# A change to a kernel

A Trainium2 kernel in Tile. Each change is traced through the code before it is run; then its result is given, and at the end why.

## The inputs

From the reference program:

~~~python
D_MODEL = 1024
BATCH = 1
SEQ = 256
DEPTH = 1
N_HEADS_A = 8
HEAD_DIM = 64
WIDTH_A = N_HEADS_A * HEAD_DIM
IDX_HEADS = 8
IDX_DIM = 64
TOPK_MAX = 256
N_HEADS_B = 8
WIDTH_B = N_HEADS_B * HEAD_DIM
N_BUCKETS = 32
MAX_DISTANCE = 128
PEER_HEADS = 8
N_KEYS = 128
N_EXPERTS = N_KEYS * N_KEYS
PEER_QDIM = 256
PEER_HALF = PEER_QDIM // 2
PEER_TOPK = 16
Q_BLOCK = 128
TOK_CHUNK = 128
EPS = 1e-6
IN_SPLIT_SIZES = (WIDTH_A, WIDTH_A, WIDTH_A,
                  IDX_HEADS * IDX_DIM, IDX_DIM, IDX_HEADS,
                  WIDTH_B, WIDTH_B, WIDTH_B,
                  D_MODEL, D_MODEL)
IN_WIDTH = 3 * WIDTH_A + IDX_HEADS * IDX_DIM + IDX_DIM + IDX_HEADS + 3 * WIDTH_B + 2 * D_MODEL
kernel_name = "hybrid_dsa_stickbreak_peer_block"
_drawn_inputs = setup_inputs
def setup_inputs(seed: int = 0) -> dict:
    key = jax.random.key(seed)
    ks = jax.random.split(key, 20)
    D = D_MODEL
    nrm = jax.random.normal
    x = nrm(ks[0], (BATCH, SEQ, D), jnp.float32)
    c = nrm(ks[1], (BATCH, D), jnp.float32)
    w_ada = nrm(ks[2], (DEPTH, D, 6 * D), jnp.float32) * (0.5 * D ** -0.5)
    b_ada = nrm(ks[3], (DEPTH, 6 * D), jnp.float32) * 0.01
    norm1_g = 1.0 + 0.05 * nrm(ks[4], (DEPTH, D), jnp.float32)
    norm2_g = 1.0 + 0.05 * nrm(ks[5], (DEPTH, D), jnp.float32)
    w_in = nrm(ks[6], (DEPTH, D, IN_WIDTH), jnp.float32) * D ** -0.5
    rel_bias = nrm(ks[7], (N_BUCKETS, N_HEADS_A), jnp.float32) * 0.5
    w_proj_a = nrm(ks[8], (DEPTH, WIDTH_A, D), jnp.float32) * WIDTH_A ** -0.5
    w_proj_b = nrm(ks[9], (DEPTH, WIDTH_B, D), jnp.float32) * WIDTH_B ** -0.5
    w_out = nrm(ks[10], (DEPTH, D, D), jnp.float32) * D ** -0.5
    peer_wq = nrm(ks[11], (DEPTH, D, PEER_HEADS * PEER_QDIM), jnp.float32) * D ** -0.5
    peer_sub_keys = nrm(ks[12], (DEPTH, PEER_HEADS, 2, N_KEYS, PEER_HALF), jnp.float32) * PEER_HALF ** -0.5
    peer_u = nrm(ks[13], (DEPTH, N_EXPERTS, D), jnp.float32) * D ** -0.5
    peer_v = nrm(ks[14], (DEPTH, N_EXPERTS, D), jnp.float32) * PEER_HEADS ** -0.5
    final_g = 1.0 + 0.05 * nrm(ks[15], (D,), jnp.float32)
    return {"x": x, "c": c, "w_ada": w_ada, "b_ada": b_ada, "norm1_g": norm1_g, "norm2_g": norm2_g,
            "w_in": w_in, "rel_bias": rel_bias, "w_proj_a": w_proj_a, "w_proj_b": w_proj_b,
            "w_out": w_out, "peer_wq": peer_wq, "peer_sub_keys": peer_sub_keys, "peer_u": peer_u,
            "peer_v": peer_v, "final_g": final_g}
def setup_inputs(seed=0):
    import zlib
    import numpy as np
    out = dict(_drawn_inputs(seed))
    spreads = {}
    factors = {'b_ada': 5.488, 'norm1_g': 4.382, 'norm2_g': 4.082, 'rel_bias': 3.143}
    for name, (base, spread) in spreads.items():
        noise = np.random.default_rng([zlib.crc32(name.encode()), seed]).standard_normal(out[name].shape)
        drawn = base * np.exp(spread * noise) if base else spread * noise
        out[name] = __import__('jax').numpy.asarray(drawn.astype(out[name].dtype))
    for name, factor in factors.items():
        out[name] = (out[name] * factor).astype(out[name].dtype)
    return out
~~~

## The kernel

This version passes the check below. Parts that the changes do not touch are left out, as marked.

~~~python
import math
from contextlib import ExitStack, nullcontext
import numpy as np
import concourse.bass as bass
import concourse.tile as tile
from concourse import mybir
F32 = mybir.dt.float32
F32R = mybir.dt.float32r
F16 = mybir.dt.float16
BF = mybir.dt.bfloat16
U32 = mybir.dt.uint32
AF = mybir.ActivationFunctionType
OP = mybir.AluOpType
AX = mybir.AxisListType
PSUM = bass.MemoryType.PSUM
DRAM = bass.MemoryType.DRAM
P = 128
T = 256
D = 1024
ND = 8
EPS = 1e-6
NEG = -3.0e38
GONE = -3.3e38
MASK = -1.0e30
GS = 16384.0
N_BUCKETS = 32
IDX_SCALE = (64 ** -0.5) * (8 ** -0.5)
RAW_AHEAD = 3
SPLIT_AHEAD = 2
VEC0 = 8
TB = 8
VC = 1
KL = 3
VEC_AHEAD = 2
VQ = lambda nc: nc.sync
S0 = 48
BUD = {"topk": 2600, "gates": 2680}
LO = 1180
BQ = 2500
class Halves:
    def __init__(self, pair):
        self.pair = pair
    def __getitem__(self, key):
        return self.pair[key[1] // 4][key[:1] + (key[1] % 4,) + key[2:]]
class Stream:
    def __init__(self, tc, pools, items):
        self.tc, self.nc, self.items = tc, tc.nc, items
        self.raw, self.hi, self.lo = pools
        self.raws, self.parts = {}, {}
        self.mark, self.marka = [], []
        self.vec, self.out = None, {"mat": 0, "vec": 0}
        self.il = self.isp = self.ic = 0
        self.share, self.by_dve = True, 0
        self.behind = {}
    def load(self):
        kind, src, _ = self.items[self.il]
        if kind == "vec":
            t = self.vec.tile([P, D], F32, tag="vraw", name="vraw")
            VQ(self.nc).dma_start(t, src)
        else:
            t = self.raw.tile([P, D], F32, tag="raw", name="raw")[:, :src.shape[-1]]
            self.nc.sync.dma_start(t, src)
        self.out[kind] += 1
        self.raws[self.il] = t
        self.il += 1
    def split(self):
        nc, tc, i = self.nc, self.tc, self.isp
        kind, _, arg = self.items[i]
        limit = {"mat": RAW_AHEAD, "vec": VEC_AHEAD}
        while self.il < len(self.items) and (self.out[self.items[self.il][0]] < limit[self.items[self.il][0]]):
            self.load()
        self.out[kind] -= 1
        raw = self.raws.pop(i)
        if kind == "vec":
            with tc.issue_after(self.low) if i >= 4 * ND else nullcontext():
                arg(raw)
        else:
            n = raw.shape[-1]
            h = self.hi.tile([P, D], F32R, tag="h", name="wh")[:, :n]
            self.marka.append(nc.scalar.activation(h, raw, AF.Copy).ins)
            l = self.lo.tile([P, D], F32R, tag="l", name="wl")[:, :n]
            if arg is None:
                arg = nc.gpsimd if self.share else nc.vector
                self.by_dve += arg is nc.vector
            with tc.issue_after(self.behind[i]) if i in self.behind else nullcontext():
                ins = arg.tensor_sub(l, raw, h.bitcast(F32)).ins
            if arg is nc.vector:
                self.low = ins
            self.parts[i] = (h, l)
        self.isp += 1
    def next(self):
        while self.items[self.ic][0] == "vec":
            if self.isp <= self.ic:
                self.split()
            self.ic += 1
        i, ahead = self.ic, 0
        while self.isp < len(self.items):
            if self.isp > i and sum(1 for k in self.parts if k > i) >= SPLIT_AHEAD:
                break
            self.split()
        self.ic += 1
        return self.parts.pop(i)
def body(tc, A, out, dbg=None):
# ... lines 104 to 106 left out
    pool = lambda name, bufs, stack=enter, **k: stack(tc.tile_pool(name=name, bufs=bufs, reuse_waits="tile", **k))
    def tap(name, t):
        if dbg is not None and name in dbg:
            nc.sync.dma_start(dbg[name], t)
    cst = pool("cst", 1)
    ring = (pool("raw", RAW_AHEAD + 1), pool("hi", SPLIT_AHEAD + 1), pool("lo", SPLIT_AHEAD + 1))
    keep = pool("keep", 1)
    scr = enter(tc.tile_pool(name="scr", bufs=1, space=DRAM))
    mod = cst.tile([P, 48], F32, name="mod")
    par = cst.tile([P, 64], F32, name="par")
    def vec(j, after=None):
        def f(raw):
            vins[j] = nc.vector.tensor_tensor_reduce(raw, raw, cond, 1.0, par[:, j:j + 1], OP.mult, OP.add,
                                                     accum_out=mod[:, j:j + 1]).ins
            if after and rstd:
                after()
        return ("vec", A["ada"][j], f)
    V = nc.vector
    rstd, vins, hins, xins, yins = [], {}, [], [], []
    items = []
    for dt in range(ND):
        items += [vec(dt), vec(8 + dt, (lambda d: lambda: make_hn(d))(dt))]
        items += [("mat", A["w1"][dt, h], V) for h in range(2)]
    late = [vec(j) for j in range(16, 48)]
    k = 0
    for nm, n in (("w2", 29), ("wpa", 4), ("wpb", 4), ("wout", 8), ("wq", 16)):
        for i in range(n):
            items.append(("mat", A[nm][i], None if nm == "wq" and i > 2 else V))
            k += 1
            while late and (32 - len(late)) * (45 - VEC0) < 32 * (k - VEC0):
                items.append(late.pop(0))
    assert not late
    for kind in "uv":
        for i in range(P):
            items.append(("mat", A[kind][i], V if kind == "v" else None))
    S = Stream(tc, ring, items)
    ident = cst.tile([P, P], F32, name="ident")
    ones = cst.tile([P, P], F32, name="ones")
    nc.vector.memset(ones, 1.0)
    nc.gpsimd.affine_select(ident, ones, pattern=[[-1, P]], base=0, channel_multiplier=1,
                            compare_op=OP.is_equal, fill=0.0)
    epsc = cst.tile([P, 1], F32, name="epsc")
    nc.vector.memset(epsc, EPS)
    identb = cst.tile([P, P], BF, name="identb")
    nc.gpsimd.tensor_copy(identb, ident)
    zb = cst.tile([P, P], BF, name="zb")
    nc.vector.memset(zb, 0.0)
    dmask = cst.tile([P, P], BF, name="dmask")
    nc.gpsimd.affine_select(dmask, zb, pattern=[[1, P]], base=0, channel_multiplier=-1,
                            compare_op=OP.is_gt, fill=MASK)
    iota = cst.tile([P, P], F32, name="iota")
    nc.gpsimd.iota(iota, pattern=[[1, P]], base=0, channel_multiplier=0, allow_small_or_imprecise_dtypes=True)
    hh = keep.tile([P, ND, T], F32R, name="hh")
    hl = keep.tile([P, ND, T], F32R, name="hl")
    x2s = ExitStack()
    x2 = pool("x2p", 1, x2s.enter_context).tile([P, ND, T], F32, name="x2")
    mixs = ExitStack()
    mix = pool("mix", 1, mixs.enter_context)
    mw = pool("mw", 2, mixs.enter_context)
    S.vec = pool("vraw", VEC_AHEAD + 1, mixs.enter_context)
    cond = mix.tile([P, D], F32, name="cond")
    low = mix.tile([P, P], F32, tag="ki2", name="low")
    nc.gpsimd.affine_select(low, ones, pattern=[[-1, P]], base=0, channel_multiplier=1,
                            compare_op=OP.is_gt, fill=0.0)
    flip32 = mix.tile([P, P], F32, tag="wiT", name="flip32")
    nc.gpsimd.affine_select(flip32, ones, pattern=[[1, P]], base=1 - P, channel_multiplier=1,
                            compare_op=OP.is_equal, fill=0.0)
    flip = mix.tile([P, P], F32R, name="flip")
    nc.gpsimd.tensor_copy(flip, flip32)
    lowr = mix.tile([P, P], F32R, name="lowr")
    nc.gpsimd.tensor_copy(lowr, low)
    onesr = mix.tile([P, P], F32R, name="onesr")
    nc.gpsimd.tensor_copy(onesr, ones)
    tc.keep_in_program_order(nc.scalar.preload_act_table(AF.Sigmoid))
    crow = mix.tile([1, D], F32, tag="q4", name="crow")
    nc.sync.dma_start(crow, A["c"])
    for i in range(0, ND, 2):
        nc.sync.dma_start(x2[:, i:i + 2], A["xT"][:, i:i + 2])
    relb = mix.tile([N_BUCKETS, 8], F32, name="relb")
    oneh = mw.tile([N_BUCKETS, 384], F32, tag="ex", name="oneh")
    for t, n in ((par, "par"), (relb, "relb"), (oneh, "oneh")):
        nc.scalar.dma_start(t, A[n])
    def preload():
        return tc.keep_in_program_order(nc.scalar.preload_act_table_set("natural_log_exp_and_others")).ins
    def rstd_of(ps, table, after=None, first=None):
        n = ps.shape[-1]
        v, s = [mw.tile([P, T], F32, tag=t, name=t)[:, :n] for t in ("b4a", "b4b")]
        r = mix.tile([P, T], F32, tag="ki2", name="rr")[:, :n]
        with tc.issue_after(table):
            nc.scalar.activation(r, ps, AF.Ln, bias=epsc, scale=1.0 / D)
        with tc.issue_after(after) if after else nullcontext():
            nc.vector.tensor_scalar(v, ps, 1.0 / D, EPS, op0=OP.mult, op1=OP.add)
        xins.append(nc.scalar.activation(r, r, AF.Exp, scale=-0.5).ins)
        if first is not None:
            S.mark.append(nc.gpsimd.tensor_mul(first, first, r).ins)
        nc.vector.tensor_mul(s, r, r)
        nc.vector.scalar_tensor_tensor(s, s, -0.5, v, op0=OP.mult, op1=OP.mult)
        if first is not None:
            nc.vector.scalar_tensor_tensor(first, s, 1.5, first, op0=OP.add, op1=OP.mult)
        nc.vector.scalar_tensor_tensor(r, s, 1.5, r, op0=OP.add, op1=OP.mult)
        return r
    def norm(dt, ts, r, g, shift):
        y = xr[:, dt, ts]
        if r is not None:
            yins.append(nc.vector.scalar_tensor_tensor(y, x2[:, dt, ts], g, r, op0=OP.mult, op1=OP.mult).ins)
        hins.append(nc.scalar.activation(hh[:, dt, ts], y, AF.Identity, bias=shift).ins)
        nc.vector.scalar_tensor_tensor(hl[:, dt, ts], y, shift, hh[:, dt, ts].bitcast(F32), op0=OP.add,
                                       op1=OP.subtract)
    def three(ps, wh, wl, xh, xl, start, stop, **k):
        nc.tensor.matmul(ps, wh, xh, start=start, stop=False, **k)
        nc.tensor.matmul(ps, wh, xl, start=False, stop=False, **k)
        nc.tensor.matmul(ps, wl, xh, start=False, stop=stop, **k)
    xr = mix.tile([P, ND, T], F32, tag="b8", name="xr")
    g1 = cst.tile([P, 16], F32, name="g1")
    bias = mix.tile([P, 8, T], F32, tag="d8", name="bias")
    brow = scr.tile([8, 384], F32, name="brow")
    def make_hn(dt):
        g, shift = g1[:, dt:dt + 1], mod[:, dt:dt + 1]
        gain = par[:, 48 + dt:49 + dt]
        nc.scalar.activation(g, mod[:, 8 + dt:9 + dt], AF.Identity, scale=gain, bias=gain)
        if dt == 0:
            norm(dt, slice(0, T), rstd[0], g, shift)
            return
        y = mw.tile([P, T], F32, tag="b4b", name="y")
        nc.scalar.activation(hh[:, dt], xr[:, dt], AF.Identity, scale=g, bias=shift)
        nc.scalar.activation(y, xr[:, dt], AF.Identity, scale=g, bias=shift)
        S.behind[4 * dt + 3] = nc.vector.tensor_sub(hl[:, dt], y, hh[:, dt].bitcast(F32)).ins
    p0s = ExitStack()
    p0 = pool("p0", 1, p0s.enter_context, space=PSUM)
    sq = mix.tile([P, ND, T], F32, tag="a8", name="sq")
    cb = [p0.tile([P, 512], F32, name=f"cb{i}") for i in range(2)]
    ss = p0.tile([P, 512], F32, name="ss")
    rb = p0.tile([P, 512], F32, name="rb")
    done = [None]
    def on_pe(*a, **k):
        with tc.issue_after(done[0]) if done[0] else nullcontext():
            done[0] = nc.tensor.matmul(*a, **k).ins
    for i in range(2):
        on_pe(cb[i], ones[:1], crow[:, i * 512:(i + 1) * 512], start=True, stop=True)
    on_act = None
    def act(*a, **k):
        nonlocal on_act
        with tc.issue_after(on_act) if on_act else nullcontext():
            on_act = nc.scalar.activation(*a, **k).ins
    hs = [slice(0, 512), slice(512, 1024)]
    for i in range(2):
        for k in (4 * i, 4 * i + 2):
            act(sq[:, k:k + 2], x2[:, k:k + 2], AF.Square)
        act(cond[:, hs[i]], cb[i], AF.Sigmoid)
    table = preload()
    nc.gpsimd.tensor_add(sq[:, :2], sq[:, :2], sq[:, 2:4])
    on_dve = None
    def dve(f, *a):
        nonlocal on_dve
        with tc.issue_after(on_dve) if on_dve else nullcontext():
            on_dve = f(*a).ins
    dve(nc.vector.tensor_mul, cond[:, hs[0]], cond[:, hs[0]], cb[0])
    dve(nc.vector.tensor_add, sq[:, 4:6], sq[:, 4:6], sq[:, 6:8])
    dve(nc.vector.tensor_add, sq[:, :2], sq[:, :2], sq[:, 4:6])
    dve(nc.vector.tensor_add, sq[:, 0], sq[:, 0], sq[:, 1])
    dve(nc.vector.tensor_mul, cond[:, hs[1]], cond[:, hs[1]], cb[1])
    on_pe(ss[:, :T], ones, sq[:, 0], start=True, stop=True)
    on_pe(rb[:8, :384], relb, oneh, start=True, stop=True)
    for _ in range(2):
        S.split()
    rstd.append(rstd_of(ss[:, :T], table, vins[0]))
    make_hn(0)
    with tc.issue_after(xins[-1]), tc.issue_after(yins[-1]):
        S.split()
        nc.vector.tensor_tensor(xr[:, 1:], x2[:, 1:], rstd[0][:, None, :].to_broadcast([P, ND - 1, T]), op=OP.mult)
        for _ in range(2):
            S.split()
    rbs = mw.tile([8, 384], F32, tag="ex", name="rbs")
    with tc.issue_after(hins[-1]):
        nc.scalar.activation(rbs, rb[:8, :384], AF.Copy)
    nc.gpsimd.dma_start(brow, rbs)
    p0s.close()
    p1s = ExitStack()
    p1 = pool("p1", 1, p1s.enter_context, space=PSUM)
    acc = [p1.tile([P, 512], F32, name=f"a{i}") for i in range(8)]
    for dt in range(ND):
        for half in range(2):
            wh, wl = S.next()
            for jj in range(8):
                j = half * 8 + jj
                three(acc[j // 2][:, (j % 2) * T:(j % 2 + 1) * T], wh[:, jj * P:(jj + 1) * P],
                      wl[:, jj * P:(jj + 1) * P], hh[:, dt], hl[:, dt], dt == 0 and j % 2 == 0, dt == ND - 1,
                      skip_group_check=True)
    qi = mix.tile([P, 4, T], F32, tag="q4", name="qi")
    qa = mix.tile([P, 4, T], F32, name="qa")
    ka = mix.tile([P, 4, T], F32, name="ka")
    qb = mix.tile([P, 4, T], F32, name="qb")
    kb = mix.tile([P, 4, T], F32, name="kb")
    ki2 = mix.tile([P, T], F32, name="ki2")
    wiT = mix.tile([P, T], F32, name="wiT")
# ... lines 302 to 304 left out
    nc.scalar.activation(wiT[64:], acc[2][64:, :T], AF.Copy)
    nc.sync.dma_start(ki2[64:], ki2[:64])
    nc.scalar.activation(qa[:, 0], acc[2][:, T:], AF.Copy, scale=0.125)
    nc.vector.tensor_copy(c3(qi, 2), acc[1])
# ... lines 309 to 316 left out
    yh = [mix.tile([P, 4, T], F32R, name="yh0"), None]
    yl = [mix.tile([P, 4, T], F32R, name="yl0"), None]
    psm = pool("psm", 2, space=PSUM)
    pats = ExitStack()
    pat = pool("pat", 6, pats.enter_context, space=PSUM)
    at = lambda: pat.tile([P, 512], F32, tag="at", name="at")
    va = mix.tile([P, 2, 512], F32, name="va")
    vb = mix.tile([P, 2, 512], F32, name="vb")
    gate = [mix.tile([P, 8, T], F32, tag="b8", name="gateA"), mix.tile([P, 8, T], F32, tag="c8", name="gateB")]
    madd = [mix.tile([P, T], BF, name=f"madd{i}") for i in range(2)]
    def attention():
        brev = mix.tile([P, 8, T], F32, tag="c8", name="brev")
        nc.sync.dma_start(brev, bass.AP(tensor=brow[:].tensor, offset=brow[:].offset,
                                        ap=[[1, P], [384, 8], [1, T]]))
        wi = mix.tile([P, 2, 8], F32, name="wi")
        w = at()
        for tt in range(2):
            nc.tensor.transpose(w[:, tt * 64:tt * 64 + 64], wiT[64:, tt * P:(tt + 1) * P], ident[64:, 64:])
        nc.vector.tensor_copy(wi, w[:, :P].rearrange("p (a b) -> p a b", a=2)[:, :, :8])
        yield
        rels = {}
        for tt in (1, 0):
            n = (tt + 1) * P
            rel = mix.tile([P, 8, n], F32, tag="a8" if tt else "r4", name=f"rel{tt}")
            rels[tt] = rel
            per = 512 // n
            for h0 in range(0, 8, 2 * per):
                for e in range(2):
                    s = at()
                    r = slice(64 * e, 64 * e + 64)
                    for k in range(per):
                        nc.tensor.matmul(s[:, k * n:(k + 1) * n], qi[r, h0 // 2 + k, tt * P:(tt + 1) * P], ki2[r, :n],
                                         start=True, stop=True)
                    nc.scalar.activation(rel[:, h0 + e:h0 + 2 * per:2], s.rearrange("p (a b) -> p a b", a=per),
                                         AF.Relu)
                yield
        for tt in (1, 0):
            n = (tt + 1) * P
            rel = rels[tt]
            sc = mw.tile([P, T], F32, tag="b4a", name="isc")[:, :n]
            nc.vector.tensor_scalar(sc, rel[:, 0], wi[:, tt, 0:1], 0.0, op0=OP.mult, op1=OP.add)
            for h in range(1, 8):
                nc.vector.scalar_tensor_tensor(sc, rel[:, h], wi[:, tt, h:h + 1], sc, op0=OP.mult, op1=OP.add)
            nc.vector.tensor_scalar(sc, sc, IDX_SCALE, None, op0=OP.mult)
            sm = mw.tile([P, T], F32, tag="b4b", name="ism")[:, :n]
            nc.gpsimd.affine_select(sm, sc, pattern=[[-1, n]], base=tt * P, channel_multiplier=1,
                                    compare_op=OP.is_ge, fill=NEG)
            yield
            m8 = mw.tile([P, 8], F32, name="m8")
# ... lines 366 to 369 left out
                    yield
            mk = mw.tile([P, T], BF, name="mk")[:, :n]
            nc.vector.tensor_scalar(mk, sm, GONE, MASK, op0=OP.not_equal, op1=OP.mult)
            nc.gpsimd.affine_select(madd[tt][:, :n], mk, pattern=[[-1, n]], base=tt * P, channel_multiplier=1,
                                    compare_op=OP.is_ge, fill=MASK)
            yield
            if tt == VC:
                b2 = mix.tile([P, 8, T], F32R, tag="b8", name="b2")
                bparts = ((yh[0], yl[0]), (b2[:, :4], b2[:, 4:]))
                for i, (bh, bl) in enumerate(bparts):
                    b = brev[:, 4 * i:4 * i + 4]
                    with tc.issue_after(S.marka[-1]):
                        nc.scalar.activation(bh, b, AF.Copy)
                        nc.gpsimd.tensor_sub(bl, b, bh.bitcast(F32))
        tap("madd", madd[1])
        for h in range(0, 8, 2):
            fl = at()
            for k, part in enumerate(bparts[h // 4]):
                nc.tensor.matmul(fl, flip, c3(part, h % 4), start=k == 0, stop=k == 1)
            nc.scalar.activation(bias[:, h:h + 2].rearrange("p a b -> p (a b)"), fl, AF.Copy)
        units = [(tt, q) for tt in (1, 0) for q in range(2)]
        L, Pm = {}, {}
        def a1(i):
            tt, q = units[i]
            n, off = (tt + 1) * P, (1 - tt) * P
            lt = [at(), at()]
            heads = [(r, e) for r in range(2) for e in range(2)]
            for r, e in heads:
                rr, hp = slice(64 * r, 64 * r + 64), 2 * q + e
                on_pe(lt[r][:, e * T:e * T + n], qa[rr, hp, tt * P:(tt + 1) * P], ka[rr, hp, :n],
                      start=e == 0, stop=False, skip_group_check=True)
            for r, e in heads:
                on_pe(lt[r][:, e * T:e * T + n], identb, madd[tt][:, :n], start=False, stop=True,
                      skip_group_check=True)
            lg = mw.tile([P, 4, T], F32, tag="b4a", name="lg")
            st = mw.tile([P, 16], F32, name="st")
            for k in range(4):
                e, r = divmod(k, 2)
                nc.vector.tensor_tensor_reduce(lg[:, k, :n], lt[r][:, e * T:e * T + n], bias[:, 4 * q + k, off:off + n],
                                               1.0, NEG, OP.add, OP.max, accum_out=st[:, k:k + 1])
            nc.vector.tensor_scalar(st[:, 4:8], st[:, 0:4], -1.0, None, op0=OP.mult)
            for k in range(4):
                nc.scalar.activation(lg[:, k, :n], lg[:, k, :n], AF.Exp, bias=st[:, 4 + k:5 + k],
# ... lines 413 to 417 left out
        def a2(i):
# ... lines 419 to 421 left out
            pt = mw.tile([P, 8, P], F32, tag="b4b", name="pt")
# ... lines 423 to 446 left out
        Z, E = {}, {}
        yh[1] = mix.tile([P, 4, T], F32R, tag="q4", name="yh1")
        yl[1] = mix.tile([P, 4, T], F32R, tag="r4", name="yl1")
        def b1(hp):
            lb = mw.tile([P, 2, 384], F32, tag="b4a", name="lb")
            ex = mw.tile([P, 2, 384], F32, name="ex")
            lm = mw.tile([P, 2, 384], F32, tag="ex", name="lm")
# ... lines 454 to 467 left out
            lh = mw.tile([P, 2, 384], F32R, tag="b4b", name="lh")
            nc.scalar.activation(lh, lm, AF.Copy)
            ll = mix.tile([P, 2, 384], F32R, name="ll")
            nc.vector.tensor_sub(ll, lm, lh.bitcast(F32))
            Z[hp] = (lb, (lh, ll))
        def b2(hp):
            lb, parts = Z.pop(hp)
            s0, s1 = at(), at()
# ... lines 476 to 488 left out
        def b3(hp):
            a = E.pop(hp)
            o = at()
            for r in range(2):
                h = 2 * hp + r
                rr = slice(64 * r, 64 * r + 64)
                nc.tensor.matmul(o[rr, :T], vb[:, 0, h * 64:h * 64 + 64], a[:, r, :T], start=True, stop=False,
                                 skip_group_check=True)
                nc.tensor.matmul(o[rr, P:T], vb[:, 1, h * 64:h * 64 + 64], a[:, r, T:], start=False, stop=True,
                                 skip_group_check=True)
            nc.scalar.activation(yh[1][:, hp], o[:, :T], AF.Copy)
            nc.vector.tensor_sub(yl[1][:, hp], o[:, :T], yh[1][:, hp].bitcast(F32))
# ... lines 501 to 511 left out
    def advance(gen):
        try:
            next(gen)
            steps[0] += 1
            return True
        except StopIteration:
            return False
    def col_piece(wh, wl, nk, xh, xl, o, jj):
        for k in range(nk):
            c = (jj * nk + k) * P
            three(o, wh[:, c:c + P], wl[:, c:c + P], xh[:, k], xl[:, k], k == 0, k == nk - 1)
    def val_piece(q, o2):
        wh, wl = S.next()
        for e in range(2):
            dt = 2 * q + e
            for tt in range(2):
                th, tl = hh[:, dt, tt * P:(tt + 1) * P], hl[:, dt, tt * P:(tt + 1) * P]
                mh, ml = wh[:, e * 512:(e + 1) * 512], wl[:, e * 512:(e + 1) * 512]
                nc.tensor.matmul(o2[tt], th, mh, start=dt == 0, stop=False)
                nc.tensor.matmul(o2[tt], th, ml, start=False, stop=False)
                nc.tensor.matmul(o2[tt], tl, mh, start=False, stop=dt == ND - 1)
    mm = lambda: psm.tile([P, 512], F32, tag="mm", name="mm")
    def values(dst):
        o2 = [mm(), mm()]
        for q in range(4):
            val_piece(q, o2)
            if q < 3:
                advance(bg)
        for tt in range(2):
            nc.scalar.activation(dst[:, tt], o2[tt], AF.Copy)
        advance(bg)
    def proj(dst, scale=1.0):
        wh, wl = S.next()
        o = mm()
        col_piece(wh, wl, ND, hh, hl, o[:, :T], 0)
        nc.scalar.activation(dst, o[:, :T], AF.Copy, scale=scale)
        advance(bg)
# ... lines 549 to 558 left out
    m1 = mix.tile([P, ND, T], F32, tag="a8", name="m1")
    ml = [mix.tile([P, 4, T], F32R, tag=t, name=f"ml{t}") for t in ("qa", "ka")]
# ... lines 561 to 567 left out
    while advance(bg):
        pass
    tap("yA", yh[0].bitcast(F32))
    tap("yB", yh[1].bitcast(F32))
    mh = mix.tile([P, ND, T], F32R, tag="d8", name="mh")
    for i in range(4):
        wh, wl = S.next()
        o = mm()
        for jj in range(2):
            col_piece(wh, wl, 4, yh[1], yl[1], o[:, jj * T:(jj + 1) * T], jj)
        m = mw.tile([P, 512], F32, tag="ex", name="m")
        for a, b in ((0, 1), (1, 2)) if i == 3 else ((0, 2),):
# ... lines 580 to 584 left out
            nc.vector.tensor_sub(f(ml[i // 2], 2 * i % 4), m[:, c], f(mh, 2 * i).bitcast(F32))
    nc.vector.scalar_tensor_tensor(g1[:, 8:], mod[:, 32:40], 1.0, par[:, 56:64], op0=OP.add, op1=OP.mult)
    mlk = Halves(ml)
    table = preload()
    ss = at()
    sq = mix.tile([P, ND, T], F32, tag="c8", name="sq2")
    xr = mix.tile([P, ND, T], F32, tag="b8", name="xr2")
    def residual(i, o):
        nc.vector.scalar_tensor_tensor(x2[:, i], o[:, :T], mod[:, 16 + i:17 + i], x2[:, i], op0=OP.mult, op1=OP.add)
        nc.scalar.activation(sq[:, i], x2[:, i], AF.Square)
        if 0 < i < ND - 1:
            nc.gpsimd.tensor_add(sq[:, 0], sq[:, 0], sq[:, i])
    two = [(S.next(), mm()) for _ in range(2)]
    for ks in (range(6), range(6, ND)):
        for (wh, wl), o in two:
            for k in ks:
                three(o[:, :T], wh[:, k * P:(k + 1) * P], wl[:, k * P:(k + 1) * P], mh[:, k], mlk[:, k], k == 0,
                      k == ND - 1)
    for i, (_, o) in enumerate(two):
        residual(i, o)
    for i in range(2, ND):
        wh, wl = S.next()
        o = mm()
        col_piece(wh, wl, ND, mh, mlk, o[:, :T], 0)
        residual(i, o)
    xscr = scr.tile([2, P, D], F32, name="xscr")
    gscr = scr.tile([8, P], F32, name="gscr")
    xts = mix.tile([P, 4, 512], F32, tag="a8", name="xts")
    def ordered(*a, **k):
        with tc.issue_after(done[0]):
            done[0] = nc.tensor.transpose(*a, **k).ins
    def turned(q, tt, d0, behind=None):
        tp = at()
        for e in range(4):
            ordered(tp[:, e * P:(e + 1) * P], x2[:, d0 + e, tt * P:(tt + 1) * P], ident)
        with tc.issue_after(behind) if behind else nullcontext():
            nc.scalar.activation(xts[:, q], tp, AF.Copy)
    turned(0, 0, 0)
    turned(1, 1, 0)
    for j in (0, ND - 1):
        on_pe(ss[:, :T], ones, sq[:, j], start=j == 0, stop=j > 0)
    nc.gpsimd.tensor_scalar(xr[:, 0], x2[:, 0], g1[:, 8:9], 0.0, op0=OP.mult, op1=OP.add)
    r = rstd_of(ss[:, :T], table, first=xr[:, 0])
    exp = xins[-1]
    for dt in range(ND):
        norm(dt, slice(0, T), r if dt else None, g1[:, 8 + dt:9 + dt], mod[:, 24 + dt:25 + dt])
    tap("x2", x2)
    tp = at()
    ordered(tp[:8, :P], mod[:, 40:48], ident)
    gr = mw.tile([8, P], F32, tag="ex", name="gr")
    with tc.issue_after(exp):
        nc.scalar.activation(gr, tp[:8, :P], AF.Copy)
    turned(2, 0, 4, exp)
    turned(3, 1, 4, exp)
    with tc.issue_after(S.mark[-1]):
        nc.gpsimd.dma_start(gscr, gr)
        for q, (tt, d0) in enumerate(((0, 0), (1, 0), (0, 512), (1, 512))):
            nc.gpsimd.dma_start(xscr[tt, :, d0:d0 + 512], xts[:, q])
    pats.close()
    mixs.close()
    x2s.close()
    scs = ExitStack()
    sps = pool("sps", 4, scs.enter_context, space=PSUM)
    main = pool("main", 1)
    Xlo = main.tile([P, S0, T], F32, name="Xlo")
    iota2 = main.tile([P, P, 2], F16, name="iota2")
    i1T = main.tile([P, T], F16, name="i1T")
    i2T = main.tile([P, T], F16, name="i2T")
    gh = main.tile([P, T], F16, name="gh")
    gl = main.tile([P, T], F16, name="gl")
    tks = ExitStack()
    tk = pool("tk", 1, tks.enter_context)
    tw = pool("tw", 2, tks.enter_context)
    ix = [[tk.tile([P, P], F32, name=f"ix{tt}{k}") for k in range(3)] for tt in range(2)]
    sk = [tk.tile([P, D], F32, name=f"sk{i}") for i in range(2)]
    for i in range(2):
        nc.gpsimd.dma_start(sk[i], A["sk"][i])
    V1 = [tk.tile([P, 8, 16], F32, name=f"V1{i}") for i in range(2)]
    V2 = [tk.tile([P, 8, 16], F32, name=f"V2{i}") for i in range(2)]
    I1 = [tk.tile([P, 8, 16], U32, name=f"I1{i}") for i in range(2)]
    I2 = [tk.tile([P, 8, 16], U32, name=f"I2{i}") for i in range(2)]
    TV = [tk.tile([P, 8, 16], F32, name=f"TV{i}") for i in range(2)]
    TP = [tk.tile([P, 8, 16], U32, name=f"TP{i}") for i in range(2)]
    scores = {}
    def top16(src, n, v, ix):
        tmp = tw.tile([P, P], F32, name="tmp")[:, :n]
        nc.vector.max(v[:, 0:8], src)
        nc.vector.max_index(ix[:, 0:8], v[:, 0:8], src)
        nc.vector.match_replace(tmp, v[:, 0:8], src, GONE)
        nc.vector.max(v[:, 8:16], tmp)
        nc.vector.max_index(ix[:, 8:16], v[:, 8:16], tmp)
    NC = 88
    row0 = tk.tile([P, 16, P], BF, name="row0")
    col = tk.tile([P, 16, P], BF, name="col")
    r1 = tk.tile([P, 16], F32, name="r1")
    r2 = tk.tile([P, 16], F32, name="r2")
# ... lines 681 to 684 left out
    def lookup(sel, table, op, vals, o):
        eq = tk.tile([P, 16, P], BF, name="eq")
# ... lines 687 to 691 left out
        step = 1
# ... lines 693 to 700 left out
    def turn(tt):
        tp = sps.tile([P, 512], F32, tag="s", name="tp")
        for k in range(3):
            nc.tensor.transpose(tp[:, k * P:(k + 1) * P], ix[tt][k], ident)
        ts = slice(tt * P, (tt + 1) * P)
        nc.scalar.activation(i1T[:, ts], tp[:, :P], AF.Copy)
        nc.scalar.activation(i2T[:, ts], tp[:, P:2 * P], AF.Copy)
        gt = tk.tile([P, P], F32, name=f"gt{tt}")
        nc.scalar.activation(gt, tp[:, 2 * P:3 * P], AF.Copy, scale=GS)
        nc.scalar.activation(gh[:, ts], gt, AF.Copy)
        nc.vector.tensor_sub(gl[:, ts], gt, gh[:, ts])
    def topk():
        cands = []
        for h in range(8):
# ... lines 715 to 722 left out
            if h % 4 == 3:
                hs = slice(h - 3, h + 1)
                for tt in range(2):
                    cand = tk.tile([P, 4, NC], F32, name=f"cand{h}{tt}")
# ... lines 727 to 734 left out
        for n, (cand, tt, h) in enumerate(cands):
# ... lines 736 to 739 left out
        nc.scalar.activation(row0, r1[:, :, None].to_broadcast([P, 16, P]), AF.Copy)
        nc.scalar.activation(col, iota[:, :16, None].to_broadcast([P, 16, P]), AF.Copy)
        nc.scalar.activation(iota2, iota[:, :, None].to_broadcast([P, P, 2]), AF.Copy)
        es = []
        for tt in range(2):
            e = tw.tile([P, 8, 16], F32, name="e")
            nc.vector.tensor_tensor(e, TV[tt], TV[tt][:, :, 0:1].to_broadcast([P, 8, 16]), op=OP.subtract)
            es.append(e)
        for tt in range(2):
# ... lines 749 to 751 left out
            c = tw.tile([P, P], F32, name="c")
            nc.vector.tensor_copy(by(c), kh(TP[tt]))
            cb = tw.tile([P, P], BF, name="cb")
            nc.vector.tensor_copy(cb, c)
            dv = tw.tile([P, 16, 8], BF, name="dv")
            i1 = tw.tile([P, 8, 16], F32, name="i1")
# ... lines 758 to 761 left out
            yield 1500
            yield from lookup(cb, row0, OP.is_ge, dv, ix[tt][0])
            if tt:
                turn(0)
            else:
                for a in es:
                    nc.scalar.activation(a, a, AF.Exp)
            m = [tw.tile([P, 8, 16], U32, name=f"m{n}") for n in (7, 3)]
            f = [tw.tile([P, P], F32, name=f"f{n}") for n in (7, 3)]
            for q, n in enumerate((7, 3)):
                nc.vector.tensor_scalar(m[q], TP[tt], n, None, op0=OP.bitwise_and)
                nc.vector.tensor_copy(by(f[q]), kh(m[q]))
            yield 900
            nc.vector.tensor_sub(f[1], f[1], f[0])
            nc.vector.scalar_tensor_tensor(f[1], c, 40.0, f[1], op0=OP.is_ge, op1=OP.mult)
            nc.vector.tensor_add(f[1], f[1], f[0])
            nc.vector.tensor_sub(f[1], f[1], c)
            nc.vector.scalar_tensor_tensor(f[1], c, 16.0, f[1], op0=OP.is_ge, op1=OP.mult)
            nc.vector.tensor_add(cb, f[1], c)
            l2 = tw.tile([P, 16, 8], BF, name="l2")
# ... lines 782 to 784 left out
            sm = tw.tile([P, 8], F32, name="sm")
            nc.vector.tensor_reduce(sm, e, op=OP.add, axis=AX.X)
            nc.vector.reciprocal(sm, sm)
            nc.vector.tensor_tensor(by(ix[tt][2]), kh(e), sm[:, None, :].to_broadcast([P, 16, 8]), op=OP.mult)
            yield 600
        yield 3000
        turn(1)
        yield 400
    X, late = [(Xlo, 0, S0)], {}
    state = {"left": 0.0, "done": 0, "gated": 0}
    def slot(i):
        t, a, _ = X[i >= S0]
        return t[:, i - a]
    def gates():
        prev = None
        for t0 in range(0, T + TB, TB):
            cur = None
            if t0 < T:
# ... lines 803 to 806 left out
                o1, oh, ol = [late["oneb"].tile(shape, F16, name=f"o{k}") for k in range(3)]
# ... lines 808 to 814 left out
            if prev:
                o1, o2, tb = prev
                gp = late["gps"].tile([P, TB, P], F32, tag="g", name="gp")
# ... lines 818 to 835 left out
    def run(gen, budget):
        state["left"] += budget
        while state["left"] > 0:
            try:
                c = next(gen)
            except StopIteration:
                state["left"] = 0.0
                return False
            if c == 0:
                state["left"] = 0.0
                return True
            state["left"] -= c
        return True
    bg = topk()
    qs = {}
    def score(h):
        sp = sps.tile([P, 512], F32, tag="s", name="sp")
        for tt in range(2):
            for c in range(2):
                nc.tensor.matmul(sp[:, (tt * 2 + c) * P:(tt * 2 + c + 1) * P], qs[c][:, tt * P:(tt + 1) * P],
                                 sk[h // 4][:, ((h % 4) * 2 + c) * P:((h % 4) * 2 + c + 1) * P], start=True, stop=True)
        s = tk.tile([P, 4, P], F32, name=f"s{h}")
        nc.scalar.activation(s.rearrange("p a b -> p (a b)"), sp, AF.Copy)
        scores[h] = s
    for j in range(16):
        n = S.by_dve
        wh, wl = S.next()
        o = sps.tile([P, 512], F32, tag="s", name="oj") if 0 < j < 3 else mm()
        col_piece(wh, wl, ND, hh, hl, o[:, :T], 0)
        if j % 2 == 0 and j > 0:
            score(j // 2 - 1)
        q = tw.tile([P, T], F32, tag=f"q{j % 2}", name=f"q{j % 2}")
# ... lines 868 to 871 left out
    def u_tile(i):
        wh, wl = S.next()
        o = mm()
        col_piece(wh, wl, ND, hh, hl, o[:, :T], 0)
        t0, x = state["gated"], slot(i)
        if t0 < T:
            nc.scalar.activation(x[:, t0:], o[:, t0:T], AF.Gelu)
        if t0:
            g = late["gel"].tile([P, T], F32, name="g")
            nc.scalar.activation(g[:, :t0], o[:, :t0], AF.Gelu)
            nc.vector.tensor_mul(x[:, :t0], g[:, :t0], x[:, :t0])
        state["done"] = i + 1
    gst, stage = ExitStack(), "topk"
    def to_gates():
        tks.close()
        scs.close()
        X.append((pool("X", 1).tile([P, P - S0, T], F32, name="Xhi"), S0, P - S0))
        late["gel"] = pool("gel", 2)
        late["oneb"] = pool("oneb", 2, gst.enter_context)
        late["gps"] = pool("gps", 2, gst.enter_context, space=PSUM)
    def coef(i):
        c = slot(i)
        ch = late["work"].tile([P, T], F32R, name="ch")
        nc.scalar.activation(ch, c, AF.Copy)
        cl = late["work"].tile([P, T], F32R, name="cl")
        nc.vector.tensor_sub(cl, c, ch.bitcast(F32))
        return ch, cl
    def to_second():
        gst.close()
        late["work"] = pool("work", 3)
    for i in range(P):
        if stage == "topk" and i == S0:
            while run(bg, 3000):
                pass
            bg, stage = None, "between"
        if stage == "between":
            to_gates()
            bg, stage = gates(), "gates"
        if i == P - 1:
            if bg is not None:
                while run(bg, 3000):
                    pass
                to_second()
# ... lines 915 to 917 left out
        if i == P - 1:
            tc.keep_in_program_order(nc.scalar.preload_act_table(AF.Sqrt))
        if bg is not None and not run(bg, BUD[stage] - LO * (S.by_dve - n)):
            if stage == "topk":
                bg, stage = None, "between"
            else:
                bg, stage = None, "second"
                to_second()
    acp = pool("acp", 1, space=PSUM)
    accs = [acp.tile([P, 512], F32, name=f"acc{q}") for q in range(4)]
    def v_part(i, cc, wt, q):
        (ch, cl), (wh, wl) = cc, wt
        ts, half = slice(q // 2 * P, q // 2 * P + P), slice(q % 2 * 512, q % 2 * 512 + 512)
        for k, (a, b) in enumerate(((ch, wh), (ch, wl), (cl, wh))):
            nc.tensor.matmul(accs[q], a[:, ts], b[:, half], start=i == 0 and k == 0, stop=i == 127 and k == 2,
                             skip_group_check=True)
    def v_tile(i, cc, wt):
        (ch, cl), (wh, wl) = cc, wt
        for tt in range(2):
            ts = slice(tt * P, (tt + 1) * P)
            for k, (a, b) in enumerate(((ch, wh), (ch, wl), (cl, wh))):
                for half in range(2):
                    nc.tensor.matmul(accs[tt * 2 + half], a[:, ts], b[:, half * 512:(half + 1) * 512],
                                     start=i == 0 and k == 0, stop=i == 127 and k == 2, skip_group_check=True)
    held = []
    for i in range(P):
        cc = nextc
        if i + 1 < P:
            nextc = coef(i + 1)
        if i < P - KL:
            v_tile(i, cc, S.next())
        else:
            held.append((i, cc, S.next()))
    wide = lambda a, n: Xlo[:, a:a + n].rearrange("p a b -> p (a b)")
    xt, g2, fg = [wide(0, 4), wide(4, 4)], wide(8, 4), wide(12, 4)
    nc.sync.dma_start(g2, gscr.rearrange("a b -> (a b)")[None, :].to_broadcast([P, D]))
    for tt in range(2):
        nc.sync.dma_start(xt[tt], xscr[tt])
    nc.sync.dma_start(fg, A["fg"].to_broadcast([P, D]))
    st = late["work"].tile([P, 2, 8], F32, name="fst")
    for tt in range(2):
        y = [wide(16 + 4 * tt + 2 * i, 2) for i in range(2)]
        for i in range(2):
            for args in held:
                v_part(*args, tt * 2 + i)
            nc.vector.tensor_mul(y[i], accs[tt * 2 + i], g2[:, hs[i]])
            nc.vector.tensor_add(y[i], y[i], xt[tt][:, hs[i]])
            nc.scalar.activation(wide(24 + 4 * tt + 2 * i, 2), y[i], AF.Square, accum_out=st[:, tt, i:i + 1])
            eng = nc.vector if tt and i else nc.gpsimd
            eng.tensor_mul(xt[tt][:, hs[i]], y[i], fg[:, hs[i]])
        a = st[:, tt]
# ... lines 969 to 982 left out
def t5_buckets():
    n = np.maximum(255 - np.arange(384), 0)
    nf = np.maximum(n, 1).astype(np.float32)
    large = 16 + (np.log(nf / 16) / math.log(128 / 16) * 16).astype(np.int32)
    return np.where(n < 16, n, np.minimum(large, N_BUCKETS - 1))
def pack(i):
    C = np.ascontiguousarray
    f = {k: np.asarray(v) for k, v in i.items()}
    A = {}
# ... lines 992 to 1017 left out
def kernel(**inputs):
# ... lines 1019 to 1022 left out
    for name, a in pack(inputs).items():
        arrays[f"in_{name}"] = a
        aps[name] = nc.dram_tensor(f"in_{name}", a.shape, mybir.dt.from_np(a.dtype), kind="ExternalInput").ap()
    o = nc.dram_tensor("out_0_dram", (T, D), F32, kind="ExternalOutput").ap()
# ... lines 1027 to 1031 left out
~~~

## The check

Each version is built for the chip and then run in the instruction-level simulator with its race detector on. The run must end, and the outputs must be finite and agree with the reference within bounds. A version can fail by a data race, a semaphore race, a deadlock, NaN or inf, wrong values, a read of memory that it has not written, or a refusal by the build. The simulator fills memory that was never written with NaN and refuses most reads of bytes that still belong to an earlier tile. Tile gives a tile its slot at its first write; tiles of one tag take their slots in the order in which the code first writes them, while other ready work may be reordered; a deadlock over slots is found when the kernel is built.

## Change 1, to the kernel above

~~~diff
--- before.py
+++ after.py
@@ -27,10 +27,11 @@
 IDX_SCALE = (64 ** -0.5) * (8 ** -0.5)
 RAW_AHEAD = 3
 SPLIT_AHEAD = 2
-VEC0 = 8
+VEC0, VEC1, NL = 8, 41, 24
 TB = 8
 VC = 1
 KL = 3
+GATE0 = 8
 VEC_AHEAD = 2
 VQ = lambda nc: nc.sync
 S0 = 48
@@ -127,13 +128,13 @@
     for dt in range(ND):
         items += [vec(dt), vec(8 + dt, (lambda d: lambda: make_hn(d))(dt))]
         items += [("mat", A["w1"][dt, h], V) for h in range(2)]
-    late = [vec(j) for j in range(16, 48)]
+    late = [vec(j) for j in range(16, 40)]
     k = 0
     for nm, n in (("w2", 29), ("wpa", 4), ("wpb", 4), ("wout", 8), ("wq", 16)):
         for i in range(n):
             items.append(("mat", A[nm][i], None if nm == "wq" and i > 2 else V))
             k += 1
-            while late and (32 - len(late)) * (45 - VEC0) < 32 * (k - VEC0):
+            while late and (NL - len(late)) * (VEC1 - VEC0) < NL * (k - VEC0):
                 items.append(late.pop(0))
     assert not late
     for kind in "uv":
@@ -155,7 +156,7 @@
     nc.gpsimd.affine_select(dmask, zb, pattern=[[1, P]], base=0, channel_multiplier=-1,
                             compare_op=OP.is_gt, fill=MASK)
     iota = cst.tile([P, P], F32, name="iota")
-    nc.gpsimd.iota(iota, pattern=[[1, P]], base=0, channel_multiplier=0, allow_small_or_imprecise_dtypes=True)
+    iotas = nc.gpsimd.iota(iota, pattern=[[1, P]], base=0, channel_multiplier=0, allow_small_or_imprecise_dtypes=True).ins
     hh = keep.tile([P, ND, T], F32R, name="hh")
     hl = keep.tile([P, ND, T], F32R, name="hl")
     x2s = ExitStack()
@@ -219,7 +220,7 @@
     xr = mix.tile([P, ND, T], F32, tag="b8", name="xr")
     g1 = cst.tile([P, 16], F32, name="g1")
     bias = mix.tile([P, 8, T], F32, tag="d8", name="bias")
-    brow = scr.tile([8, 384], F32, name="brow")
+    brow = [scr.tile([8, 384], F32R, name=f"brow{i}") for i in range(2)]
     def make_hn(dt):
         g, shift = g1[:, dt:dt + 1], mod[:, dt:dt + 1]
         gain = par[:, 48 + dt:49 + dt]
@@ -269,6 +270,9 @@
     on_pe(rb[:8, :384], relb, oneh, start=True, stop=True)
     for _ in range(2):
         S.split()
+    cscr = scr.tile([1, D], F32, name="cscr")
+    with tc.issue_after(iotas):
+        nc.gpsimd.dma_start(cscr, cond[:1])
     rstd.append(rstd_of(ss[:, :T], table, vins[0]))
     make_hn(0)
     with tc.issue_after(xins[-1]), tc.issue_after(yins[-1]):
@@ -279,7 +283,12 @@
     rbs = mw.tile([8, 384], F32, tag="ex", name="rbs")
     with tc.issue_after(hins[-1]):
         nc.scalar.activation(rbs, rb[:8, :384], AF.Copy)
-    nc.gpsimd.dma_start(brow, rbs)
+    rbh, rbl = [mw.tile([8, 384], F32R, tag=f"rb{i}", name=f"rb{i}") for i in range(2)]
+    with tc.issue_after(hins[-1]):
+        nc.scalar.activation(rbh, rbs, AF.Copy)
+    nc.gpsimd.tensor_sub(rbl, rbs, rbh.bitcast(F32))
+    for part, row in zip((rbh, rbl), brow):
+        nc.gpsimd.dma_start(row, part)
     p0s.close()
     p1s = ExitStack()
     p1 = pool("p1", 1, p1s.enter_context, space=PSUM)
@@ -325,9 +334,12 @@
     gate = [mix.tile([P, 8, T], F32, tag="b8", name="gateA"), mix.tile([P, 8, T], F32, tag="c8", name="gateB")]
     madd = [mix.tile([P, T], BF, name=f"madd{i}") for i in range(2)]
     def attention():
-        brev = mix.tile([P, 8, T], F32, tag="c8", name="brev")
-        nc.sync.dma_start(brev, bass.AP(tensor=brow[:].tensor, offset=brow[:].offset,
-                                        ap=[[1, P], [384, 8], [1, T]]))
+        b2 = mix.tile([P, 8, T], F32R, tag="b8", name="b2")
+        bparts = ((yh[0], yl[0]), (b2[:, :4], b2[:, 4:]))
+        for i in range(2):
+            for part, row in zip(bparts[i], brow):
+                nc.gpsimd.dma_start(part, bass.AP(tensor=row[:].tensor, offset=row[:].offset + 4 * i * 384,
+                                                  ap=[[1, P], [384, 4], [1, T]]))
         wi = mix.tile([P, 2, 8], F32, name="wi")
         w = at()
         for tt in range(2):
@@ -373,14 +385,6 @@
             nc.gpsimd.affine_select(madd[tt][:, :n], mk, pattern=[[-1, n]], base=tt * P, channel_multiplier=1,
                                     compare_op=OP.is_ge, fill=MASK)
             yield
-            if tt == VC:
-                b2 = mix.tile([P, 8, T], F32R, tag="b8", name="b2")
-                bparts = ((yh[0], yl[0]), (b2[:, :4], b2[:, 4:]))
-                for i, (bh, bl) in enumerate(bparts):
-                    b = brev[:, 4 * i:4 * i + 4]
-                    with tc.issue_after(S.marka[-1]):
-                        nc.scalar.activation(bh, b, AF.Copy)
-                        nc.gpsimd.tensor_sub(bl, b, bh.bitcast(F32))
         tap("madd", madd[1])
         for h in range(0, 8, 2):
             fl = at()
@@ -594,7 +598,7 @@
         nc.scalar.activation(sq[:, i], x2[:, i], AF.Square)
         if 0 < i < ND - 1:
             nc.gpsimd.tensor_add(sq[:, 0], sq[:, 0], sq[:, i])
-    two = [(S.next(), mm()) for _ in range(2)]
+    two = [(S.next(), at()) for _ in range(2)]
     for ks in (range(6), range(6, ND)):
         for (wh, wl), o in two:
             for k in ks:
@@ -629,15 +633,9 @@
     for dt in range(ND):
         norm(dt, slice(0, T), r if dt else None, g1[:, 8 + dt:9 + dt], mod[:, 24 + dt:25 + dt])
     tap("x2", x2)
-    tp = at()
-    ordered(tp[:8, :P], mod[:, 40:48], ident)
-    gr = mw.tile([8, P], F32, tag="ex", name="gr")
-    with tc.issue_after(exp):
-        nc.scalar.activation(gr, tp[:8, :P], AF.Copy)
     turned(2, 0, 4, exp)
     turned(3, 1, 4, exp)
     with tc.issue_after(S.mark[-1]):
-        nc.gpsimd.dma_start(gscr, gr)
         for q, (tt, d0) in enumerate(((0, 0), (1, 0), (0, 512), (1, 512))):
             nc.gpsimd.dma_start(xscr[tt, :, d0:d0 + 512], xts[:, q])
     pats.close()
@@ -765,7 +763,8 @@
                 turn(0)
             else:
                 for a in es:
-                    nc.scalar.activation(a, a, AF.Exp)
+                    with tc.issue_after(state["gelu"]):
+                        state["gelu"] = nc.scalar.activation(a, a, AF.Exp).ins
             m = [tw.tile([P, 8, 16], U32, name=f"m{n}") for n in (7, 3)]
             f = [tw.tile([P, P], F32, name=f"f{n}") for n in (7, 3)]
             for q, n in enumerate((7, 3)):
@@ -875,7 +874,7 @@
         col_piece(wh, wl, ND, hh, hl, o[:, :T], 0)
         t0, x = state["gated"], slot(i)
         if t0 < T:
-            nc.scalar.activation(x[:, t0:], o[:, t0:T], AF.Gelu)
+            state["gelu"] = nc.scalar.activation(x[:, t0:], o[:, t0:T], AF.Gelu).ins
         if t0:
             g = late["gel"].tile([P, T], F32, name="g")
             nc.scalar.activation(g[:, :t0], o[:, :t0], AF.Gelu)
@@ -899,6 +898,9 @@
     def to_second():
         gst.close()
         late["work"] = pool("work", 3)
+        late["row"] = pool("row", 1)
+        late["cond"] = late["row"].tile([P, D], F32, name="cond2")
+        nc.sync.dma_start(late["cond"], cscr.to_broadcast([P, D]))
     for i in range(P):
         if stage == "topk" and i == S0:
             while run(bg, 3000):
@@ -939,8 +941,21 @@
                 for half in range(2):
                     nc.tensor.matmul(accs[tt * 2 + half], a[:, ts], b[:, half * 512:(half + 1) * 512],
                                      start=i == 0 and k == 0, stop=i == 127 and k == 2, skip_group_check=True)
-    held = []
+    held, row = [], None
     for i in range(P):
+        j, step = divmod(i - GATE0, 10)
+        if 0 <= j < ND and step == 0:
+            row = late["row"].tile([P, D], F32, name="row")
+            nc.sync.dma_start(row, A["ada"][40 + j])
+        if 0 <= j < ND and step == 5:
+            nc.vector.tensor_tensor_reduce(row, row, late["cond"], 1.0, par[:, 40 + j:41 + j], OP.mult, OP.add,
+                                           accum_out=mod[:, 40 + j:41 + j])
+        if i == GATE0 + 10 * ND:
+            tp = mm()
+            nc.tensor.transpose(tp[:8, :P], mod[:, 40:48], ident)
+            gr = late["work"].tile([8, P], F32, name="gr")
+            nc.scalar.activation(gr, tp[:8, :P], AF.Copy)
+            nc.gpsimd.dma_start(gscr, gr)
         cc = nextc
         if i + 1 < P:
             nextc = coef(i + 1)
~~~

### Trace

1. The diff in order.
 - Constants: `VEC1, NL = 41, 24` and `GATE0 = 8` are new.
 - `late` shrinks to vec(16..39), with a new pacing test.
 - `iotas` names an instruction.
 - `brow` becomes two F32R DRAM tiles.
 - `cscr` (DRAM) receives `cond[:1]`.
 - `rbh`/`rbl` (mw tags rb0, rb1) are written and stored.
 - `brev` (tag c8) goes; `b2` (tag b8), `yh[0]` and `yl[0]` are filled by gpsimd DMA.
 - The split of `brev` goes.
 - `two` takes `at()` banks.
 - The early `gr`/`gscr` block goes.
 - The Exp of `es` is queued behind a Gelu.
 - `to_second` opens pool `row` and loads `cond2`.
 - The v loop loads eight ada rows, reduces them into mod[:, 40:48], and transposes at i = 88.

2. Bias path: do hi and lo reach the right places? `zip(bparts[i], brow)` pairs yh[0] with brow[0] (hi) and yl[0] with brow[1] (lo), and b2's halves likewise. The last element is offset 1536 + 127 + 3*384 + 255 = 3070, below 3072. The Trainium skill's DMA page says a float32r destination always casts and a cast needs SWDGE; both the stores and the loads are on `nc.gpsimd`. Stores precede loads in the code, through the same DRAM tiles. Closed.

3. Tag b8: the order is xr, b2, gateA, xr2. xr is last read when hh/hl are built in phase 1, before attention starts. b2's last readers are the `flip` matmuls, as before. Moving b2's first write earlier puts no reader of xr behind it. c8 only loses a member.

4. SBUF in the mix phase: rb0 and rb1 add 2 tags * 2 bufs * 1536 = 6144 bytes. The visible tiles come to about 196 KB against about 212,800 bytes. Hidden lines may add some; nothing visible overflows.

5. `cscr`: is `cond` complete? Both `dve(nc.vector.tensor_mul, cond...)` lines precede the DMA, and `ones[:1]` as stationary gives every partition the same row. Row 0 is therefore the whole value, and later vec calls write `raw`, not `cond`.

6. SBUF in the second phase, in bytes.
 - cst: 192+256+512+512+32+256*3+512+64 = 2848.
 - ring 10*4096 = 40960; keep 16384.
 - main: 49152+512+4*512 = 51712. Xhi 81920. gel 2048.
 - work: 3*(1024+1024+64+512) = 7872. row: 2*4096 = 8192.
 - The total is 211,936, which leaves about 900 below about 212,800. It fits on the printed lines; the tail at 969 to 982 is left out.

7. V loop indices: for i = 0..7 divmod gives j = -1, which is skipped. i = 8 loads ada[40] and i = 13 reduces it; i = 48 loads ada[44]; i = 78 loads ada[47] and i = 83 reduces it. i = 88 gives j = 8, excluded, and triggers the transpose. All eight columns of mod[:, 40:48] are written by then. The PSUM count is psm 2 + acp 4 = 6 banks. gscr is written before the g2 load in the code, and `par` and `ident` live in cst.

8. `two` from `at()`: pat has 6 slots, so the two fit. They are released by `residual`. `state["gelu"]`: is it set before the Exp? The topk generator is advanced in the u loop. Whether the hidden q loop lines advance it is not visible, and the first visible `run` follows u_tile's Gelu. Nothing printed breaks here.

9. The pacing of `late`. vec(j) writes mod[:, j] only when S.split traces it. Who needs the columns? `g1[:, 8:]` reads `mod[:, 32:40]` right after the wpb loop, before `two`. Matrices taken by then: 29 + 4 + 4 = 37. How far has split gone at the 37th next()?

10. In next(), the break is `self.isp > i and sum(... k > i) >= SPLIT_AHEAD`, with SPLIT_AHEAD 2. At call 36 it stops once matrices 37 and 38 are split. At call 37 only 38 counts as ahead, so the vec items after 38 are split, then matrix 39, and the loop breaks. The vec items placed after matrix 39 are not traced.

11. How many vec items sit at or before k = 38? The loop pops while popped*33 < 24*(k-8).
 - First trips: at k = 8 the test is 0 < 0, no pop; at k = 9 it is 0 < 24, one pop, then 33 < 24 fails.
 - Middle: at k = 24 the right side is 384; 11*33 = 363 pops the 12th, 396 stops.
 - At k = 37 the right side is 24*29 = 696; 21*33 = 693 pops the 22nd, then 726 stops, and at k = 38 (24*30 = 720) it still stops.
 - The 23rd needs 726 < 24*(k-8), so k = 39 (744). The 24th needs 759, so k = 40 (768).
 
 At the g1 line 22 items are traced: columns 16..37. vec(38) sits after matrix 39 and vec(39) after matrix 40.

12. Did the old pacing cover it? popped*37 < 32*30 = 960: 25*37 = 925 pops the 26th, 962 stops. Columns 16..41 were written, so 32:40 was complete. The new pace is 24 columns over 33 steps, slower than 32 over 37, and that loses two columns.

13. Could something else write mod[:, 38:40] earlier? `mod` comes from cst with no memset on printed lines; its only writers are the accum_out in vec and the new 40..47 reduce. The five explicit S.split calls only advance the same list and do not change the stopping point of step 10. The g1 line is unchanged by the diff. Dependencies follow code order, so the later vec(38) and vec(39) are ordered after this read as overwrites, not before it.

14. Consequence: `scalar_tensor_tensor(g1[:, 8:], mod[:, 32:40], ...)` reads columns 38 and 39, holding the never-written fill. This holds on every schedule.

15. Other columns: mod[:, 16:24] is complete long before `residual`. mod[:, 24:32] is the 9th to 16th pop, complete by k = 29.

16. Weighing: the bias path, the DRAM scratch, the slots and the gate loop close on printed lines; the second-phase space is tight but fits. The pacing fault is certain and comes earliest: an SBUF read of two mod columns that nothing has written. The forecast is a read of unwritten memory, which would otherwise show as NaN downstream.

Verdict before the run: it reads memory that it has not written, or goes out of bounds (chance of passing: 7 in 100).

### Result

The version read memory that it had not written, or went out of bounds.

~~~text
RuntimeError: Attempt to read data for sbuf tensor mod_72 (id: 6) accessed memory that's partially uninitialized
~~~

## Trying a fix

Steps 9 to 14 already find it: the tensor `mod_72` in the message is `mod`, and the partially uninitialized read is likely `mod[:, 32:40]`, whose columns 38 and 39 come late. The last of the 24 pops must fall by k = 38; `VEC1` sets that pace.

~~~diff
--- before.py
+++ after.py
@@ -28,5 +28,5 @@
 RAW_AHEAD = 3
 SPLIT_AHEAD = 2
-VEC0, VEC1, NL = 8, 41, 24
+VEC0, VEC1, NL = 8, 38, 24
 TB = 8
 VC = 1
~~~

With `VEC1 = 38` the 24th pop needs 23*30 = 690 < 24*(k-8), met at k = 37 by 696. `vec(39)` then follows matrix 37 and is traced in the 36th call, one call before the deadline. Tile sizes and the item count stay. The `vraw` order shifts slightly but remains below the old density of 32 over 37. The late gate path has not been proven by the stopped run, so a hidden second fault is the main risk. Chance of passing: 87 in 100.

The patched version passed the check.

The pass confirms that the patched version builds and meets the check's bounds; it was not run on a chip. The patch cures the fault: columns 38 and 39 are now written before the `g1` line reads them. It adds no dependency and keeps all the other parts of the change, giving up only a little of the slower spread of the late columns. No other printed place needs mending. The new gate loop passed only together with the rest.

## Why change 1 failed

The deciding rule is that dependencies follow code order, so a write traced later cannot feed an earlier read. The order in which `next` traces the items comes from the item list and the look-ahead, not from the schedule. Before the change only the faster pace protected the `g1` line: it had columns 16 to 41 traced by then, and no assertion ties the pace to that read. A chip would be harmed: `g1[:, 14:16]` would be computed from leftover bytes (not run).

The trace in hindsight. The forecast before the run was right, and by the real cause. Step 11 decided it, with step 10's stopping rule and step 12's comparison with the old pace; all three hold.
Step 9 assumes that all 29 w2 matrices are taken before the read, partly in left-out lines. Step 8 rested on left-out lines for whether `state["gelu"]` is set before the Exp. Step 6 left the left-out tail lines unchecked, and step 4 the hidden lines of the mix phase. The patched version differs only in `VEC1`, so its pass settles for the check that these build and run, as do the bias path and the gate loop of steps 2 and 7. It settles nothing about the chip.

To carry over. When a change alters the pacing that interleaves producer items into a prefetched stream, compute at the first consumer, with the look-ahead depth included, how many producers have been traced, and compare that with the highest column it reads.
